# A change to a kernel

A Trainium2 kernel in raw Bass. Each change is traced through the code before it is run; then its result is given, and at the end why.

## The inputs

From the reference program:

~~~python
D_MODEL = 1024
BATCH = 1
SEQ = 512
DEPTH = 2
EPS = 1e-6
ROPE_THETA = 500000.0
Q_BLOCK = 128
D_FF = 2816
NEG_BIG = -1e30
FORCE_SCORE = 1e9
A_HEADS = 6
A_Q_RANK = 192
A_KV_RANK = 128
A_NOPE = 64
A_ROPE = 32
A_V = 64
B_HEADS = 6
B_KV_GROUPS = 2
B_HPG = B_HEADS // B_KV_GROUPS
B_DH = 64
B_ROT = B_DH // 4
CMP_LEN = 32
CMP_STRIDE = 16
SLC_LEN = 64
SLC_TOPN = 16
WINDOW = 512
C_HEADS = 4
C_DH = 32
C_ROT = C_DH // 4
MIX_WIDTH = A_HEADS * A_V + B_HEADS * B_DH + C_HEADS * 2 * C_DH
A_COLS = A_Q_RANK + A_KV_RANK + A_ROPE
B_COLS = B_HEADS * B_DH + 6 * B_KV_GROUPS * B_DH + 3 * B_HEADS
C_COLS = 3 * C_HEADS * 2 * C_DH
IN_COLS = A_COLS + B_COLS + C_COLS
DEPTH_2 = 1
D_MIX = D_MODEL
ATTN_HEAD_DIM = 64
ATTN_HEADS = (D_MIX // 2) // ATTN_HEAD_DIM
ATTN_WIDTH = ATTN_HEADS * ATTN_HEAD_DIM
DILATED_PATTERNS = ((128, 1), (512, 4), (2048, 16))
ALIBI_MAX_BIAS = 8.0
HGRN_KEY_DIM = 128
HGRN_VAL_DIM = 128
HGRN_HEADS = (D_MIX - ATTN_WIDTH) // HGRN_VAL_DIM
def setup_inputs(seed=0):
    out = dict(first_inputs(seed))
    for name, value in second_inputs(seed + 1).items():
        if name != "x":
            out[name + "_2"] = value
    return out
def setup_inputs(seed=0):
    import zlib
    import numpy as np
    out = dict(_drawn_inputs(seed))
    spreads = {}
    factors = {'ffn1_norm': 3.199,
     'mla_q_norm': 8.0,
     'mla_kv_norm': 5.676,
     'nsa_pe_k': 7.491,
     'diff_lk2': 2.71,
     'diff_sub_norm': 3.958,
     'ffn2_norm': 3.801,
     'norm1_w_2': 3.356,
     'attn_q_norm_w_2': 7.552,
     'attn_k_norm_w_2': 8.0,
     'hgrn_lb_fwd_2': 7.317,
     'hgrn_lb_bwd_2': 8.0,
     'hgrn_out_norm_w_2': 5.171,
     'norm2_w_2': 4.223}
    for name, (base, spread) in spreads.items():
        noise = np.random.default_rng([zlib.crc32(name.encode()), seed]).standard_normal(out[name].shape)
        drawn = base * np.exp(spread * noise) if base else spread * noise
        out[name] = jnp.asarray(drawn.astype(out[name].dtype))
    for name, factor in factors.items():
        out[name] = (out[name] * factor).astype(out[name].dtype)
    return out
~~~

## The kernel

This version passes the check below. Parts that the changes do not touch are left out, as marked.

~~~python
import math
import numpy as np
import concourse.bass as bass
from concourse import mybir
F32 = mybir.dt.float32
F32R = mybir.dt.float32r
BF16 = mybir.dt.bfloat16
I32 = mybir.dt.int32
ALU = mybir.AluOpType
ACT = mybir.ActivationFunctionType
AX = mybir.AxisListType
P = 128
D = 1024
T = 512
LAYERS = 2
KC = D // P
NT = T // P
D_FF = 2816
FFN_ITEMS = D_FF // P
# ... lines 20 to 22 left out
A_HEADS, A_QR, A_NOPE, A_ROPE = 6, 192, 64, 32
A_DK = A_NOPE + A_ROPE
B_GROUPS, B_HPG, B_DH = 2, 3, 64
B_HEADS = B_GROUPS * B_HPG
B_ROT = B_DH // 4
CMP_LEN, CMP_STRIDE = 32, 16
# ... lines 29 to 42 left out
SLOTS = 4
ITEM = 3 * D
WCOLS = ITEM // KC
MOE_SLOTS = 8
MIX_ITEMS = 12
# ... lines 48 to 50 left out
SECOND_OUT = FEATURE_ITEMS + TOKEN_ITEMS
# ... lines 52 to 55 left out
COL_FFN1, COL_MIX, COL_FFN2 = 0, 16, 32
# ... lines 57 to 64 left out
SPREAD_AT = COL_DK + 1
ROW_LAM = 0
# ... lines 67 to 73 stand in the diff
C_IOTA = C_INV + 3
N_CONST = C_IOTA + CAP
# ... lines 76 to 78 left out
def constants():
    c = np.zeros((P, N_CONST), np.float32)
    c[:, C_ID:C_ID + P] = np.eye(P)
    for b in range(2):
# ... lines 83 to 93 stand in the diff
    c[:, C_ROWM] = p >= CMP_LEN - 1
    for n, (period, first, rot) in enumerate(((P, 64, A_ROPE), (64, 0, B_ROT), (32, 0, C_ROT))):
        inv = (1.0 / (np.float32(THETA) ** (np.arange(0, rot, 2, dtype=np.float32) / np.float32(rot)))).astype(np.float32)
        for b in range(0, P, period):
# ... lines 98 to 101 left out
    mult = np.zeros(dist.shape)
# ... lines 103 to 113 left out
        self.at, self.own, self.reg, self.rate, self.mark = {}, {}, None, {}, {}
# ... lines 115 to 119 left out
    def next(self, sem, n=1, lag=0):
        self.at[sem.name] = self.at.get(sem.name, 0) + n
        return self.value(sem, self.at[sem.name] - lag)
    def skip(self, sem, n=1):
        self.at[sem.name] = self.at.get(sem.name, 0) + n
# ... lines 125 to 127 left out
    def made(self, sem, lag=0):
# ... lines 129 to 139 left out
def program(nc, ffn_w, mix_w, second_w, moe_w, x_in, pos_in, cols_in, rows_in, const_in, const2_in, out):
# ... lines 141 to 151 left out
    ring = sb("ring", SLOTS * ITEM).rearrange("p (s n) -> p s n", s=SLOTS)
    mix = sb("mix", 18432)
    const = sb("const", N_CONST)
# ... lines 155 to 160 left out
    sq = sb("sq", 2 * T).rearrange("p (b n) -> p b n", b=2)
    rms = sb("rms", T)
    small = sb("small", 320)
    ones = sb("ones", P)
# ... lines 165 to 168 left out
    bank = [banks[:, b] for b in range(8)]
    def new(*names):
        made = [nc.alloc_semaphore(n) for n in names]
        return made if len(names) > 1 else made[0]
    consts_in, second_in, stored = new("consts_in", "second_in", "stored")
    gains_in, ones_ready, tables_ready = new("gains_in", "ones_ready", "tables_ready")
    chunk_in = [new(f"chunk_in{k}") for k in range(KC)]
    w_in = [new(f"w_in{s}") for s in range(SLOTS)]
# ... lines 177 to 179 left out
    step_dve, step_act, for_act, for_dve = new("step_dve", "step_act", "for_act", "for_dve")
    x_high, x_low, x_squared, x_summed = new("x_high", "x_low", "x_squared", "x_summed")
    sums_ready, mean_ready, root_ready = new("sums_ready", "mean_ready", "root_ready")
    gate_ready, gate_scaled = new("gate_ready", "gate_scaled")
    x2_squared, x2_summed, sums2_ready, x_final = new("x2_squared", "x2_summed", "sums2_ready", "x_final")
# ... lines 185 to 190 stand in the diff
    expert_up, expert_silu, expert_hid = new("expert_up", "expert_silu", "expert_hid")
    hid_turned, hid_copied, y_high = new("hid_turned", "hid_copied", "y_high")
    spread_turned, spread_copied = new("spread_turned", "spread_copied")
    piece_high, piece_split = new("piece_high", "piece_split")
    prod_ready, taken_act, taken_dve = new("prod_ready", "taken_act", "taken_dve")
    rot_ready, cos_done, rope_done = new("rot_ready", "cos_done", "rope_done")
# ... lines 197 to 220 left out
    cst = lambda at, n=1, r=slice(0, P): const[r, at:at + n]
# ... lines 222 to 225 left out
    QA, KA = chunks(0, 6), chunks(3072, 6)
    VA = view(6144, NT * 384, a=NT)
    CQ, CKV = chunks(7680, 2), chunks(8704, 1)
    QB, KB = chunks(9216, 3), view(10752, 4 * 544, a=4)
# ... lines 230 to 232 left out
    QC, KCc = chunks(14248, 2), chunks(15272, 2)
    VC = view(16296, NT * 256, a=NT)
    MORE, QUERY_RMS = view(17320, T), view(17832, T)
    KEYS, WIDE = slice(0, T), slice(T, T + CMP_LEN)
    THIRDS_HI = rounded("thirds_hi", "prob", 0, 6 * T).rearrange("p (b n) -> p b n", b=3)
    LAM, CB = small[:, 0:4], small[:, 4:8]
    MIXED_HI, MIXED_LO = h_lo, h_hi
    SILU, GU = chunks(0, 2), chunks(1024, 2)
    parts = rounded("ffn_parts", "mix", 2048, 14336)
    W_UP = parts[:, 0:8192].rearrange("p (b s n) -> p b s n", b=2, s=2)
    W_DOWN = parts[:, 8192:12288].rearrange("p (b s n) -> p b s n", b=2, s=2)
    SQUARES, SQ_SUM = [mix[:, 0:T], mix[:, 2 * T:3 * T], mix[:, 3 * T:4 * T]], mix[:, T:2 * T]
    FFN_X = [(h_hi, h_lo, parts[:, 12288:14336].rearrange("p (b s n) -> p b s n", b=2, s=2)),
             (rounded("x_parts_high", "prob", 0, KC * T).rearrange("p (k t) -> p k t", k=KC),
              rounded("x_parts_low", "mix", 14336, KC * T).rearrange("p (k t) -> p k t", k=KC),
              rounded("ffn_hidden", "h_lo", 0, 4 * T).rearrange("p (b s n) -> p b s n", b=2, s=2))]
    OUT_HI = [rounded(f"out_hi{n}", "mix", at, D).rearrange("p (k n) -> p k n", k=KC) for n, at in enumerate((7680, 10752, 11776))]
# ... lines 250 to 256 left out
    COS = [table[:, 1024 * n:1024 * n + 512] for n in range(3)]
    SIN = [table[:, 1024 * n + 512:1024 * n + 1024] for n in range(3)]
# ... lines 259 to 281 left out
    TOKENS_HI = [rounded("token_cols0", "mix", 16384, 4 * T), rounded("token_cols1", "prob", 0, 4 * T)]
# ... lines 283 to 324 left out
    def job(terms, p0, rows_, n, dst, scale=None, need=(), free=0, add=False, piece=None):
# ... lines 326 to 328 left out
    def mixer_jobs(b):
        r = []
        def feature(item, c0, m, dst, scale=None):
            at = sum(j["piece"] is not None for j in r)
            cut = lambda a: a[:, (b + item) % SLOTS].rearrange("p (k n) -> p k n", k=KC)[:, :, c0:c0 + m]
            hi = THIRDS_HI[:, (at + 1) % 3][:, 0:KC * m].rearrange("p (k n) -> p k n", k=KC)
            lo = cut(ring_lo)
            r.append(job([t for k in range(KC) for t in in_parts(hi[:, k], lo[:, k], h_hi[:, k], h_lo[:, k])], 0, m, T,
                         [(slice(0, m), dst)], scale, piece=dict(item=b + item, first=c0 == 0, raw=cut(ring), hi=hi, lo=lo)))
        feature(0, 0, 128, CQ[:, 0])
        feature(0, 128, 114, CQ[0:114, 1])
        feature(0, 242, 128, CKV[:, 0])
        for j in range(3):
            feature(1, P * j, P, KB[:, j, KEYS])
        for j in range(3):
            feature(2, P * j, P, QB[:, j], B_DH ** -0.5)
        w = ring[:, (b + MLA_ITEM) % SLOTS, :]
        uq = w[:, 0:1152].rearrange("p (k n) -> p k n", k=2)
        for m in range(A_HEADS):
            r.append(job([(uq[:, 0, 96 * m:96 * m + 96], CQ[:, 0]), (uq[0:96, 1, 96 * m:96 * m + 96], CQ[0:96, 1])],
                         0, 96, T, [(slice(0, 96), QA[0:96, m])], A_DK ** -0.5))
        for m in range(0, A_HEADS, 2):
            r.append(job([(w[:, 1152 + 64 * m:1280 + 64 * m], CKV[:, 0])], 0, P, T,
                         [(slice(64 * e, 64 * e + 64), KA[0:64, m + e]) for e in range(2)]))
        for i in range(NT):
            r.append(job([(CKV[:, 0, i * P:(i + 1) * P], w[:, 1536:1920])], 0, P, 384, [(slice(0, P), VA[:, i])]))
        feature(6, 0, P, KB[:, 3, KEYS])
        for j in range(2):
            feature(6, P + P * j, P, CQ[:, j])
        for j in range(2):
            feature(7, P * j, P, QC[:, j], C_DH ** -0.5)
        feature(7, 256, P, KCc[:, 0])
        feature(8, 0, P, KCc[:, 1])
        for j in range(2):
            feature(8, P + P * j, P, CQ[:, j])
        for n in (2, 5, 8, 21, 24, 27):
            r[n]["free"] = 1
        return r
    def mixed_out(b, his=OUT_HI, values=[(MIXED_HI[:, k, :], MIXED_LO[:, k, :]) for k in range(KC)]):
        r = []
        for q in range(KC):
            item, c0, width = b + q // 3, P * (q % 3), 384 if q < 6 else 256
            cut = lambda a: a[:, item % SLOTS, 0:KC * width].rearrange("p (k n) -> p k n", k=KC)[:, :, c0:c0 + P]
            hi, lo = his[q % len(his)], cut(ring_lo)
            r.append(job([t for k in range(KC) for t in in_parts(hi[:, k], lo[:, k], *values[k])], 0, P, T, x[:, q],
                         add=True, free=int(q in (2, 5, 7)), piece=dict(item=item, first=c0 == 0, raw=cut(ring), hi=hi, lo=lo)))
        return r
    def second_out(b):
        return mixed_out(b, WEIGHTS_HI, list(zip(SECOND_HI, SECOND_LO)))
    SECOND_FEATURES = [X[:, j] for X in (QD, KD, ZF, ZB, HQ) for j in range(4)]
    SECOND_TOKENS = [V[:, :, c:c + 256] for V in (GG, VI, VD) for c in (0, 256)]
    FEATURES = len(SECOND_FEATURES)
    def second_jobs(b):
        r = []
        for f, dst in enumerate(SECOND_FEATURES):
            item, c0, width = b + f // 3, P * (f % 3), 384 if f < 18 else 256
            cut = lambda a: a[:, item % SLOTS, 0:KC * width].rearrange("p (k n) -> p k n", k=KC)[:, :, c0:c0 + P]
            hi, lo = THIRDS_HI[:, f % 3][:, 0:D].rearrange("p (k n) -> p k n", k=KC), cut(ring_lo)
            r.append(job([t for k in range(KC) for t in in_parts(hi[:, k], lo[:, k], h_hi[:, k, :], h_lo[:, k, :])], 0, P, T, dst,
                         free=int(f % 3 == 2 or f == FEATURES - 1), piece=dict(item=item, first=c0 == 0, raw=cut(ring), hi=hi, lo=lo)))
        for n, dst in enumerate(SECOND_TOKENS):
            item = b + FEATURE_ITEMS + n
            cut = lambda a: a[:, item % SLOTS, 0:KC * 256].rearrange("p (k n) -> p k n", k=KC)
            hi, lo = TOKENS_HI[n % 2].rearrange("p (k n) -> p k n", k=KC), cut(ring_lo)
# ... lines 393 to 397 left out
    def two(sides, to, first=True, last=True, gate=(None, None), bias=None):
        return dict(tiles=[t for t, _ in sides], vs=[v for _, v in sides], to=to, first=first, last=last, gate=gate, bias=bias, at=0)
    def in_order(pairs):
        at = -1
        for u in pairs:
            at += u["first"]
            u["at"] = at
        return pairs
    def causal(q, k, v):
        return [dict(q=q[:, i * P:(i + 1) * P], k=k[:, 0:(i + 1) * P], n=(i + 1) * P, mask=(tri16, i * P),
                     blocks=i + 1, rows=P) for i in range(NT)], [v(j) for j in range(NT)]
    def mixer_pairs():
# ... lines 410 to 417 left out
        for j in range(B_HPG):
            gates = lambda w: [[GATE[:, i, 3 * (g * B_HPG + j) + w:3 * (g * B_HPG + j) + w + 1] for i in range(NT)] for g in range(B_GROUPS)]
            half = [slice(64 * g, 64 * g + 64) for g in range(B_GROUPS)]
            r.append(two([([dict(q=QB[s, j, i * P:(i + 1) * P], k=KCMP[s, :], n=N_CMP, mask=(cmp16(i), 0), blocks=1, rows=N_CMP)
                            for i in range(NT)], [VCMP[0:N_CMP, g, :]]) for g, s in enumerate(half)], 3 + j, True, False, gates(0)))
# ... lines 423 to 431 stand in the diff
            sides = []
            for m in (2 * n, 2 * n + 1):
                s = slice(64 * (m % 2), 64 * (m % 2) + 64)
                sides.append(([dict(q=QD[s, n, i * P:(i + 1) * P], k=KD[s, n], n=T, mask=None, blocks=NT, rows=P) for i in range(NT)],
# ... lines 436 to 444 left out
    def normed_pairs(pairs, a, lag):
        u = pairs_done(pairs, a, lag)
        return u if u is not None and u["to"] >= 6 else None
    HB = view(16384, 2 * 896, a=2)
# ... lines 449 to 469 stand in the diff
    projected = lambda n: n if n < 9 else n - len(LATENT_JOBS)
# ... lines 471 to 483 left out
    per_layer = 2 * FFN_ITEMS + MIX_ITEMS
# ... lines 485 to 495 left out
    for l in range(LAYERS):
        released += [release(down_split, 1) for n in range(FFN_ITEMS)]
        jobs = mixer_jobs(0)
# ... lines 499 to 508 left out
    def _(sp):
        def load(n, src):
            if n >= SLOTS:
                sp.wait_ge(*released[n - SLOTS])
            sp.dma_start(ring[:, n % SLOTS, :], src).then_inc(w_in[n % SLOTS], 16)
        def load_loop(n, src, trips):
            with sp.Fori(1, 1 + trips) as i:
                for r in range(SLOTS):
                    done, v = released[n + r]
                    each = released[n + r + 1][1] - v
                    sp.wait_ge(done, (i - 1) * (SLOTS * each) + v)
                    sp.dma_start(ring[:, (n + r) % SLOTS, :],
                                 src[bass.ds(i * SLOTS + r, 1)].rearrange("a p n -> (a p) n")).then_inc(w_in[(n + r) % SLOTS], 16)
        def load_ffn(n, src):
            for r in range(2 if n == 0 else 0, SLOTS):
                load(n + r, src[r])
            load_loop(n, src, FFN_TRIPS)
# ... lines 526 to 535 stand in the diff
        for l in range(LAYERS):
            b = l * per_layer
            load_ffn(b, ffn_w[2 * l])
            for r in range(MIX_ITEMS):
                load(b + FFN_ITEMS + r, mix_w[l, r])
            load_ffn(b + FFN_ITEMS + MIX_ITEMS, ffn_w[2 * l + 1])
        for r in range(SECOND_ITEMS):
            if r == SECOND_ITEMS - 1:
                sp.wait_ge(attended, LAYERS + 1)
            load(base_second + r, second_w[r])
        STEPS = MOE_SLOTS // 2
        def up_loads(j, src):
            if j < len(MOE_PAIR):
                sp.dma_start(MOE_PAIR[j][:, 0:4096], src[:, 0:4096]).then_inc(up_in[j], 16)
# ... lines 550 to 587 left out
    def _(pool):
        c = Count()
        pool.memset(ones, 1.0).then_inc(ones_ready, 1)
        pool.wait_ge(ones_ready, 1)
        def mixer_inputs(b):
            pieces_ = [j["piece"] for j in mixer_jobs(b) if j["piece"]]
            turns, done = turned_pairs(), c.at.get(rope_done.name, 0)
            def low(*list_):
                for n in list_:
                    q = pieces_[n]
                    pool.wait_ge(piece_high, c.next(piece_high))
                    pool.wait_ge(cos_done, c.made(cos_done))
# ... lines 600 to 606 stand in the diff
                    pool.tensor_tensor(X, X, cos, ALU.mult).then_inc(cos_done, c.one(cos_done))
            low(0, 1)
            low(2, 3, 4, 5, 6)
            if b == FFN_ITEMS:
# ... lines 611 to 614 left out
            pool.wait_ge(rope_done, done + 1)
            for m in range(A_HEADS):
                last = pool.tensor_copy(KA[64:96, m], CQ[64:96, 1])
# ... lines 618 to 638 stand in the diff
                if lows and a in LOWS_AT:
# ... lines 640 to 646 left out
        def out_low(q):
            pool.wait_ge(piece_high, c.next(piece_high))
            pool.tensor_tensor(q["lo"], q["raw"], q["hi"].bitcast(F32), ALU.subtract).then_inc(piece_split, 1)
        def up_low(base, n):
            w, s = ring[:, (base + n) % SLOTS, 0:2048], W_UP[:, n % 2]
            pool.wait_ge(w_high, c.next(w_high))
            pool.tensor_tensor(s[:, 1], w, s[:, 0].bitcast(F32), ALU.subtract).then_inc(up_split, 1)
        def down_low(base, n):
            w, s = ring[:, (base + n) % SLOTS, 2048:3072], W_DOWN[:, n % 2]
# ... lines 656 to 662 stand in the diff
            for j in mixed_out(b)[len(LOWS_AT):]:
                out_low(j["piece"])
            up_low(base, 0)
            up_low(base, 1)
            down_low(base, 0)
        def ffn(base):
            for n in range(SLOTS):
                up_low(base, n + 2)
                down_low(base, n + 1)
            with pool.Fori(0, FFN_TRIPS) as i:
                c.loop(i, {w_high: 2 * SLOTS})
                for r in range(SLOTS):
                    up_low(base, r + 2)
                    down_low(base, r + 1)
                c.looped(FFN_TRIPS)
            for n in range(SLOTS * (FFN_TRIPS + 1), FFN_ITEMS - 1):
                if n + 2 < FFN_ITEMS:
                    up_low(base, n + 2)
                down_low(base, n + 1)
# ... lines 682 to 693 left out
            pool.tensor_tensor(q["lo"], q["raw"], q["hi"].bitcast(F32), ALU.subtract).then_inc(piece_split, 1)
# ... lines 695 to 708 left out
        for m in range(H_HEADS):
            for n, w in enumerate(LEVELS):
# ... lines 711 to 713 left out
                for d in range(2):
# ... lines 715 to 719 left out
                    pool.tensor_tensor(DD[d][:, n % 2].rearrange("p (i j w) -> p i j w", i=NT, w=2 * w), v,
                                       v[:, :, :, r:r + 1].to_broadcast([P, NT, 64 // w, 2 * w]), ALU.subtract).then_inc(diff_ready, 1)
# ... lines 722 to 728 left out
    def _(act):
        c = Count()
# ... lines 731 to 740 stand in the diff
                act.wait_ge(chunk_in[k], 16)
            else:
                act.wait_ge(after, c.next(after))
            act.activation(hi[:, k], x[:, k], ACT.Copy, scale=col(gain + k)).then_inc(x_high, 1)
# ... lines 745 to 753 left out
        def ffn_start(base, gain, after):
# ... lines 755 to 763 stand in the diff
            down_high(base, 0)
        def mixed(b, base, gain):
            lows = [j["piece"] for j in mixed_out(b)]
            done = c.at.get(prod_ready.name, 0)
            def high(n):
# ... lines 769 to 772 left out
                act.activation(q["hi"], q["raw"], ACT.Copy).then_inc(piece_high, 1)
# ... lines 774 to 791 left out
        def ffn(base):
            def silu(n):
                act.wait_ge(gate_scaled, c.next(gate_scaled))
                act.activation(SILU[:, n % 2], SILU[:, n % 2], ACT.Silu).then_inc(silu_ready, 1)
            def next_up_high(n):
                act.wait_ge(up_ready, c.next(up_ready))
                up_high(base, n)
            for n in range(SLOTS):
                silu(n)
                next_up_high(n + 2)
# ... lines 802 to 810 stand in the diff
                for r in range(SLOTS):
                    silu(r)
                    next_up_high(r + 2)
                    down_high(base, r + 1)
                c.looped(FFN_TRIPS)
            for n in range(SLOTS * (FFN_TRIPS + 1), FFN_ITEMS):
                silu(n)
                if n + 2 < FFN_ITEMS:
                    next_up_high(n + 2)
                else:
                    c.skip(up_ready)
                if n + 1 < FFN_ITEMS:
                    down_high(base, n + 1)
        def attention(pairs, PT, highs=(), behind=None):
            steps = NT * len(pairs)
            turns, sums = c.at.get(pT_ready.name, 0), c.at.get(pv_ready.name, 0)
# ... lines 827 to 1170 left out
    def _(pe):
        c = Count()
        mm = nc.tensor.matmul
# ... lines 1174 to 1176 left out
        def first_pair(outs, parts, hi, lo, ready, sums=True):
# ... lines 1178 to 1190 left out
        def arrived(n):
            pe.wait_ge(w_in[n % SLOTS], c.next(w_in[n % SLOTS], 16))
        def transposed(src):
            for q in range(KC):
                pe.wait_ge(fold_copied, c.next(fold_copied, 1, lag=2))
                for i in range(NT):
# ... lines 1197 to 1203 stand in the diff
            rope0 = c.at.get(rope_done.name, 0)
            for n in range(3):
                c.skip(w_in[(b + n) % SLOTS], 16)
            def taken(n):
                if n in LATENT_JOBS:
                    pe.wait_ge(taken_act, act0 + n - LATENT_JOBS[0] + 1)
                else:
                    pe.wait_ge(taken_dve, dve0 + projected(n) + 1)
            def product(*list_):
                for n in list_:
                    j = jobs[n]
                    if j["piece"]:
                        pe.wait_ge(piece_split, c.next(piece_split))
                    if n > 3:
                        taken(n - 4)
# ... lines 1219 to 1231 stand in the diff
                    pe.wait_ge(cmp_copied, c.next(cmp_copied))
                if t == 2:
                    pe.wait_ge(values_act, c.next(values_act, 2, lag=1))
                if t == 3:
                    pe.wait_ge(values_dve, c.next(values_dve, 2, lag=1))
# ... lines 1237 to 1242 left out
            product(2, 3)
            for g, s in enumerate(mla_groups(l)):
                for k, (v, squares) in enumerate(s["src"]):
# ... lines 1246 to 1268 stand in the diff
            pe.wait_ge(rope_done, rope0 + 2)
# ... lines 1270 to 1281 left out
            for g in range(B_GROUPS):
                mm(bank[6][64 * g:64 * g + 64, 64:64 + N_CMP], w[0][0:64, 2048:2112], HID[0:64, g], start=True, stop=True)
# ... lines 1284 to 1315 stand in the diff
            def terms(n, at):
# ... lines 1317 to 1348 left out
        def second_inputs(b):
            jobs = second_jobs(b)
            act0, dve0 = c.at.get(taken_act.name, 0), c.at.get(taken_dve.name, 0)
            def taken(n):
                if n < FEATURES:
                    pe.wait_ge(taken_dve, dve0 + n + 1)
                else:
                    pe.wait_ge(taken_act, act0 + n - FEATURES + 1)
# ... lines 1357 to 1426 left out
        def attention(pairs, PT, early=None):
# ... lines 1428 to 1472 left out
            for a in range(steps + VALUES + 9):
# ... lines 1474 to 1484 left out
                if u:
                    pe.wait_ge(o_squared, c.next(o_squared))
                    mm(bank[4 + u["at"] % 2], cst(C_BLK, P), QC[:, u["to"] - 6], start=True, stop=True).then_inc(o_sums, 1)
# ... lines 1488 to 1490 left out
            c.skip(o_mean, len(normed))
# ... lines 1492 to 1497 stand in the diff
            meet(pe, c, "pe")
            mixed(b + OUT_ITEM)
            ffn(b + MIX_ITEMS, *FFN_X[1])
# ... lines 1501 to 1504 left out
        for m in range(H_HEADS):
            for n, w in enumerate(LEVELS):
                pe.wait_ge(lvl_ready, c.next(lvl_ready))
                pe.wait_ge(lvl_put, c.next(lvl_put, 1, lag=2))
# ... lines 1509 to 1542 left out
        outs, taken = second_out(base_second + SECOND_OUT), c.at.get(taken_dve.name, 0)
# ... lines 1544 to 1651 left out
        def experts_down(n):
            pe.wait_ge(hid_copied, c.next(hid_copied))
            pe.wait_ge(down_in[n % 4], c.next(down_in[n % 4], EXPERT_LANDED[n % 4]))
            for s in range(2):
                for e in range(2):
                    half = slice(64 * e, 64 * e + 64)
# ... lines 1658 to 1693 left out
    def _(dve):
        c = Count()
        V = nc.vector
        def step(ins):
            ins.then_inc(step_dve, c.one(step_dve))
            dve.wait_ge(step_dve, c.made(step_dve))
# ... lines 1700 to 1708 stand in the diff
            for part in TWO_PI:
                step(V.scalar_tensor_tensor(ang, rnd, -part, ang, ALU.mult, ALU.add))
            step(V.tensor_scalar(tmp, ang, math.pi / 2, None, ALU.add))
            step(V.tensor_scalar(rnd, tmp, math.pi, -2 * math.pi, ALU.is_gt, ALU.mult))
# ... lines 1713 to 1719 stand in the diff
            V.tensor_copy(mask16[:, 2 * P:], cst(C_CMP, NT * N_CMP))
        def x_rest(gain, hi, lo, *list_):
            for k in list_:
                dve.wait_ge(x_high, c.next(x_high))
                V.scalar_tensor_tensor(lo[:, k], x[:, k], col(gain + k), hi[:, k].bitcast(F32), ALU.mult, ALU.subtract).then_inc(x_low, 1)
# ... lines 1725 to 1734 left out
        def second_inputs():
# ... lines 1736 to 1751 left out
            def head_scale(j):
                dve.wait_ge(head_root, j + 1)
                step(V.reciprocal(HEAD_RMS[j % 2], HEAD_RMS[j % 2]))
                X = SECOND_FEATURES[j]
# ... lines 1756 to 1785 left out
        def mixer_inputs(l):
            jobs, turns = mixer_jobs(0), turned_pairs()
            done, turned_ = c.at.get(prod_ready.name, 0), c.at.get(values_turned.name, 0)
            lam_init = 0.8 - 0.6 * math.exp(-0.3 * l)
            def take(*list_):
                for n in list_:
# ... lines 1792 to 1795 left out
                        dve.wait_ge(values_turned, turned_ + VALUE_JOBS.index(n) - 1)
# ... lines 1797 to 1809 stand in the diff
                dve.wait_ge(values_turned, turned_ + t + 1)
# ... lines 1811 to 1816 left out
            V.tensor_copy(KB[:, 0:2, WIDE], cols[:, pe0:pe0 + 2 * CMP_LEN].rearrange("p (a n) -> p a n", a=2)).then_inc(tails_ready, 1)
# ... lines 1818 to 1820 left out
            V.tensor_reduce(LAM[:, 0:2], lp.rearrange("p (a n) -> p a n", a=2), AX.X, ALU.add).then_inc(for_act, 1)
# ... lines 1822 to 1827 left out
            for g in groups:
                dve.wait_ge(mla_root, c.next(mla_root))
                step(V.reciprocal(g["rms"], g["rms"]))
# ... lines 1831 to 1846 stand in the diff
            take(22)
# ... lines 1848 to 1860 stand in the diff
            step(V.tensor_tensor(LAM[:, 2:3], LAM[:, 0:1], LAM[:, 1:2], ALU.subtract))
            V.tensor_scalar(LAM[:, 3:4], LAM[:, 2:3], -1.0, -lam_init, ALU.mult, ALU.add)
            dve.wait_ge(for_dve, c.next(for_dve))
            step(V.tensor_scalar(GATE, GATE, 1.0, None, ALU.add))
# ... lines 1865 to 1874 stand in the diff
            take(30)
            take_values(3)
            c.skip(prod_ready, len(jobs))
# ... lines 1878 to 1883 left out
        def hidden_parts(n, hidden):
# ... lines 1885 to 1888 left out
            V.tensor_tensor(g[:, 1], GU[:, n % 2], g[:, 0].bitcast(F32), ALU.subtract).then_inc(gu_ready, c.one(gu_ready))
        def add_down(scale):
            for q in range(KC):
# ... lines 1892 to 1898 stand in the diff
                hidden_parts(n + 1, hidden)
# ... lines 1900 to 1905 stand in the diff
            for n in range(SLOTS):
                both(n)
                if n < len(aside):
                    aside[n]()
            with dve.Fori(0, FFN_TRIPS) as i:
                c.loop(i, {gate_ready: SLOTS, silu_ready: SLOTS, up_ready: SLOTS, gu_ready: SLOTS, down_ready: SLOTS * KC,
                           down_used: SLOTS * KC, step_dve: 2 * SLOTS})
                for r in range(SLOTS):
                    both(r)
                c.looped(FFN_TRIPS)
            gate_part(FFN_ITEMS - 1)
            hidden_parts(FFN_ITEMS - 1, hidden)
            add_down(0.5)
            add_down(0.5)
# ... lines 1920 to 1929 left out
        def attention(pairs, PT, factor=1.0, gain=None, behind=None):
            steps = NT * len(pairs)
            sums, turns = c.at.get(pv_ready.name, 0), c.at.get(pT_ready.name, 0)
# ... lines 1933 to 1972 left out
            for a in range(steps + VALUES + 9):
# ... lines 1974 to 1987 left out
                    V.tensor_scalar(rms, bank[4 + u["at"] % 2], 1.0 / (64 * factor ** 2), EPS / factor ** 2, ALU.mult, ALU.add).then_inc(o_mean, 1)
                    c.skip(o_done)
                for part in range(NT):
                    u = normed_pairs(pairs, a, 6 + part)
                    if u:
                        if part == 0:
                            dve.wait_ge(o_root, c.next(o_root))
                        cut = slice(P * part, P * part + P)
# ... lines 1996 to 2001 left out
                if u:
                    dve.wait_ge(o_high, c.next(o_high))
                    V.tensor_tensor(MIXED_LO[:, u["to"]], KCc[:, u["to"] - 6], MIXED_HI[:, u["to"]].bitcast(F32), ALU.subtract).then_inc(o_done, 1)
            c.skip(pT_ready, 2 * steps)
# ... lines 2006 to 2017 stand in the diff
            if m < H_HEADS:
# ... lines 2019 to 2035 left out
        for m in range(H_HEADS):
# ... lines 2037 to 2043 left out
            def product(n):
                w, at = LEVELS[n], n % 2
                for d in range(2):
                    dve.wait_ge(decay_ready, c.next(decay_ready))
                    if w > 1:
                        V.tensor_tensor(halves(LEVEL_KEYS[:, at], w)[d], halves(k[d], w)[d], halves(EE[0][:, at], w)[d], ALU.mult)
                V.tensor_tensor(LEVEL_QUERIES[:, at], q, rms if w == 1 else EE[1][:, at], ALU.mult).then_inc(lvl_ready, 1)
# ... lines 2051 to 2217 left out
    ffn_w = np.stack([units(a[f"ffn{f}_wg"][l], a[f"ffn{f}_wu"][l], a[f"ffn{f}_wd"][l]) for l in range(LAYERS) for f in (1, 2)])
# ... lines 2219 to 2276 left out
    const, const2 = constants()
    arrays = dict(
        ffn_w=ffn_w, mix_w=np.stack(mixes), second_w=second, moe_w=moe_w,
# ... lines 2280 to 2288 left out
~~~

## The check

Each version is built for the chip and then run in the instruction-level simulator with its race detector on. The run must end, and the outputs must be finite and agree with the reference within bounds. A version can fail by a data race, a semaphore race, a deadlock, NaN or inf, wrong values, a read of memory that it has not written, or a refusal by the build. The simulator fills memory that was never written with NaN and refuses most reads of bytes that still belong to an earlier tile.

## Change 1, to the kernel above

~~~diff
--- before.py
+++ after.py
@@ -67,7 +67,7 @@
 ROW_OUT = LAYERS * 4 * C_DH
 N_ROWS = ROW_OUT + H_DK + 56
 C_ID, C_BLK, C_TRI = 0, 128, 256
-C_RA, C_RB, C_RC = 384, 512, 640
+C_SIGN, C_RC = 384, 640
 C_CMP = 768
 C_ROWM = C_CMP + NT * N_CMP
 C_INV = C_ROWM + 1
@@ -83,11 +83,10 @@
         c[64 * b:64 * b + 64, C_BLK + 64 * b:C_BLK + 64 * b + 64] = 1
     p = np.arange(P)
     c[:, C_TRI:C_TRI + P] = np.where(p[None, :] <= p[:, None], 0, NEG)
-    for at, period, first, half in ((C_RA, P, 64, 16), (C_RB, 64, 0, 8), (C_RC, 32, 0, 4)):
+    for n, (period, first, half) in enumerate(((P, 64, 16), (64, 0, 8), (32, 0, 4))):
+        c[:, C_SIGN + n] = 1
         for b in range(0, P, period):
-            for i in range(half):
-                c[b + first + half + i, at + b + first + i] = -1
-                c[b + first + i, at + b + first + half + i] = 1
+            c[b + first:b + first + half, C_SIGN + n] = -1
     for i in range(NT):
         last = np.arange(N_CMP) * CMP_STRIDE + CMP_LEN - 1
         c[:, C_CMP + i * N_CMP:C_CMP + (i + 1) * N_CMP] = np.where(last[None] <= (i * P + p)[:, None], 0, NEG)
@@ -185,6 +184,7 @@
     head_squared, head_sums, head_mean, head_root = new("head_squared", "head_sums", "head_mean", "head_root")
     column_ready, column_copied, gains_ready = new("column_ready", "column_copied", "gains_ready")
     forget_ready, forget_gated, log_ready = new("forget_ready", "forget_gated", "log_ready")
+    first_up_in = new("first_up_in")
     w_high, up_split, down_split = new("w_high", "up_split", "down_split")
     up_ready, silu_ready, gu_ready, down_ready, down_used = new("up_ready", "silu_ready", "gu_ready", "down_ready", "down_used")
     y_ready, y_copied = new("y_ready", "y_copied")
@@ -423,9 +423,9 @@
             for w in (1, 2):
                 r.append(two([causal(QB[s, j], KB[s, 1 + w], lambda t, g=g, w=w: VB[:, t, 128 * (w - 1) + 64 * g:128 * (w - 1) + 64 * g + 64])
                               for g, s in enumerate(half)], 3 + j, False, w == 2, gates(w)))
-        for n in range(A_HEADS // 2):
-            r.append(two([causal(QA[0:96, m], KA[0:96, m], lambda j, m=m: VA[:, j, 64 * m:64 * m + 64]) for m in (2 * n, 2 * n + 1)], n))
-        return in_order(r)
+        heads = [two([causal(QA[0:96, m], KA[0:96, m], lambda j, m=m: VA[:, j, 64 * m:64 * m + 64]) for m in (2 * n, 2 * n + 1)], n)
+                 for n in range(A_HEADS // 2)]
+        return in_order(heads[:1] + r + heads[1:])
     def dilated_pairs():
         r = []
         for n in range(E_HEADS // 2):
@@ -449,21 +449,22 @@
     OUT_BANKS = (0, 1, 6, 7, 4, 5, 3, 1)
     HIGHS_AT, LOWS_AT = (57, 59, 61), (58, 60, 62)
     def row_of(pairs, a):
-        return a % NT
+        return NT - 1 - a % NT if a < NT else a % NT
     def mla_groups(l):
         a = COL_MLAQ + 2 * l
         return [dict(src=[(CQ[:, 0], sq[:, 0]), (CQ[0:64, 1], sq[0:64, 1])], gain=[col(a), col(a + 1, slice(0, 64))], rms=QUERY_RMS, width=A_QR),
                 dict(src=[(CKV[:, 0], MORE)], gain=[col(COL_MLAKV + l)], rms=MORE, width=128)]
+    SWAPPED = [[(i + half) % (2 * half) if i < 2 * half else i for i in range(32)] for half in (16, 8, 4)]
     def turned_pairs():
         s, a = slice(64, 96), slice(0, 96)
-        r = [(CQ[s, 1], const[s, C_RA + 64:C_RA + 96], 0, 1)]
-        r += [(KB[:, j, KEYS], cst(C_RB, P), 1, 3 + j) for j in (0, 2)]
-        r += [(QB[:, j], cst(C_RB, P), 1, 6 + j) for j in range(3)]
-        r += [(QA[a, m], const[a, C_RA:C_RA + 96], 0, 9 + m) for m in range(A_HEADS)]
-        r += [(KB[:, 3, KEYS], cst(C_RB, P), 1, 22)]
-        r += [(X, cst(C_RC, P), 2, 25 + n) for n, X in enumerate((QC[:, 0], QC[:, 1], KCc[:, 0], KCc[:, 1]))]
+        r = [(CQ[s, 1], 0, 1)]
+        r += [(KB[:, j, KEYS], 1, 3 + j) for j in (0, 2)]
+        r += [(QB[:, j], 1, 6 + j) for j in range(3)]
+        r += [(QA[a, m], 0, 9 + m) for m in range(A_HEADS)]
+        r += [(KB[:, 3, KEYS], 1, 22)]
+        r += [(X, 2, 25 + n) for n, X in enumerate((QC[:, 0], QC[:, 1], KCc[:, 0], KCc[:, 1]))]
         cut = lambda t, X: t[X.start_partition():X.start_partition() + X.shape[0], :]
-        return [(X, R, cut(COS[k], X), cut(SIN[k], X), n) for X, R, k, n in r]
+        return [(X, SWAPPED[k], cut(COS[k], X), cut(SIN[k], X), n) for X, k, n in r]
     TURNED_VALUES = [VB[:, :, 0:P], VB[:, :, P:2 * P], VC[:, :, 0:P], VC[:, :, P:2 * P]]
     VALUE_JOBS = (23, 24, 29, 30)
     LATENT_JOBS = range(9, 22)
@@ -526,10 +527,11 @@
             for r in range(SLOTS * (FFN_TRIPS + 1), FFN_ITEMS):
                 load(n + r, src[r])
         sp.dma_start(cols, cols_in).then_inc(gains_in, 16)
-        load(0, ffn_w[0, 0])
+        sp.dma_start(ring[:, 0, 0:2048], ffn_w[0, 0][:, 0:2048]).then_inc(first_up_in, 16)
         for k in range(KC):
             sp.dma_start(x[:, k], x_in[:, k]).then_inc(chunk_in[k], 16)
         load(1, ffn_w[0, 1])
+        sp.dma_start(ring[:, 0, 2048:ITEM], ffn_w[0, 0][:, 2048:ITEM]).then_inc(w_in[0], 16)
         sp.dma_start(mix[:, 16384:16384 + T].bitcast(I32), pos_in).then_inc(consts_in, 16)
         for dst, src in ((rows, rows_in), (const, const_in)):
             sp.dma_start(dst, src).then_inc(consts_in, 16)
@@ -600,7 +602,7 @@
                     pool.tensor_tensor(q["lo"], q["raw"], q["hi"].bitcast(F32), ALU.subtract).then_inc(piece_split, 1)
             def cosine(*list_):
                 for n in list_:
-                    X, R, cos, sin, job_ = turns[n]
+                    X, swap, cos, sin, from_ = turns[n]
                     pool.wait_ge(piece_split, c.next(piece_high, 0))
                     pool.wait_ge(cos_done, c.made(cos_done))
                     pool.wait_ge(rot_ready, c.next(rot_ready))
@@ -618,21 +620,21 @@
             last.then_inc(key_copied, 1)
             pool.wait_ge(key_copied, c.next(key_copied))
             low(8)
-            cosine(2, 3, 4)
-            low(9, 10, 11)
-            cosine(5, 6, 7)
-            low(12)
+            cosine(2, 3, 4, 5, 6, 7)
+            low(9)
             cosine(8, 9)
-            low(13)
+            low(10)
             cosine(10, 11)
-            low(14)
+            low(11, 12)
             cosine(12)
+            low(13, 14)
+            cosine(13)
             low(15)
-            cosine(13)
+            cosine(14)
             low(16)
-            cosine(14)
+            cosine(15)
             low(17)
-            cosine(15, 16)
+            cosine(16)
             c.skip(rope_done, len(turns))
         def attention(pairs, lows=()):
             for a in range(NT * len(pairs)):
@@ -656,7 +658,11 @@
             pool.wait_ge(w_high, c.next(w_high))
             pool.tensor_tensor(s[:, 1], w, s[:, 0].bitcast(F32), ALU.subtract).then_inc(down_split, 1)
         def ffn_start(base):
-            up_low(base, 0)
+            if base:
+                up_low(base, 0)
+            else:
+                c.skip(w_high)
+                pool.wait_ge(up_split, 1)
             up_low(base, 1)
             down_low(base, 0)
         def mixed(b, base):
@@ -731,10 +737,15 @@
         def arrived(n):
             act.wait_ge(w_in[n % SLOTS], c.next(w_in[n % SLOTS], 16))
         def up_high(base, n):
-            arrived(base + n)
+            if base + n:
+                arrived(base + n)
+            else:
+                act.wait_ge(first_up_in, 16)
             act.activation(W_UP[:, n % 2, 0], ring[:, (base + n) % SLOTS, 0:2048], ACT.Copy).then_inc(w_high, 1)
         def down_high(base, n):
             act.wait_ge(down_ready, c.next(down_ready, KC, lag=2 * KC))
+            if base + n == 0:
+                arrived(0)
             act.activation(W_DOWN[:, n % 2, 0], ring[:, (base + n) % SLOTS, 2048:3072], ACT.Copy).then_inc(w_high, 1)
         def x_part(k, gain, hi, after=None):
             if after is None:
@@ -755,9 +766,11 @@
             up_high(base, 0)
             if base:
                 act.wait_ge(up_ready, c.next(up_ready, 0))
-            up_high(base, 1)
+                up_high(base, 1)
             for k in range(KC):
                 x_part(k, gain, h_hi, after)
+            if base == 0:
+                up_high(base, 1)
             for k in range(KC):
                 x_square(k)
             x_root()
@@ -802,9 +815,10 @@
                 down_high(base, n + 1)
                 if base == 0 and n == SLOTS - 1:
                     for m in range(3):
-                        for part in (SIN, COS):
-                            act.wait_ge(for_act, c.next(for_act))
-                            last = act.activation(part[m], part[m], ACT.Sin)
+                        act.wait_ge(for_act, c.next(for_act))
+                        act.activation(SIN[m], SIN[m], ACT.Sin, scale=cst(C_SIGN + m))
+                        act.wait_ge(for_act, c.next(for_act))
+                        last = act.activation(COS[m], COS[m], ACT.Sin)
                     last.then_inc(tables_ready, 1)
             with act.Fori(0, FFN_TRIPS) as i:
                 c.loop(i, {gate_scaled: SLOTS, up_ready: SLOTS, down_ready: SLOTS * KC, **{s: 16 for s in w_in}})
@@ -1197,7 +1211,7 @@
                     last = nc.tensor.transpose(bank[4 + q % 2][:, P * i:P * i + P], src(q, i), ident)
                 last.then_inc(fold_ready, 1)
         def mixer_inputs(l, b):
-            jobs, turns = mixer_jobs(b), turned_pairs()
+            jobs = mixer_jobs(b)
             if l == 0:
                 pe.wait_ge(consts_in, 48)
             act0, dve0 = c.at.get(taken_act.name, 0), c.at.get(taken_dve.name, 0)
@@ -1219,13 +1233,6 @@
                     for k, (w, r) in enumerate(j["terms"]):
                         last = mm(bank[n % 4][0:j["rows"], 0:j["n"]], w, r, start=k == 0, stop=k == len(j["terms"]) - 1)
                     last.then_inc(prod_ready, 1)
-            def rotate(*list_):
-                for n in list_:
-                    X, R, cos, sin, from_ = turns[n]
-                    taken(from_)
-                    pe.wait_ge(rope_done, c.next(rope_done, 1, lag=2))
-                    p0, r = X.start_partition(), X.shape[0]
-                    mm(bank[4 + n % 2][p0:p0 + r, :], R, X, start=True, stop=True).then_inc(rot_ready, 1)
             def turn_values(t):
                 taken(VALUE_JOBS[t])
                 if t == 0:
@@ -1246,23 +1253,15 @@
                     pe.wait_ge(mla_squared, c.next(mla_squared))
                     last = mm(bank[6 + g], ones[0:squares.shape[0], :], squares, start=k == 0, stop=k == len(s["src"]) - 1)
                 last.then_inc(mla_sums, 1)
-            product(4)
-            rotate(0, 1)
-            product(5)
+            product(4, 5)
             pe.wait_ge(mla_mean, c.next(mla_mean, 2))
             for i in range(NT):
                 last = nc.tensor.transpose(bank[6][:, 32 * i:32 * i + 18], CQ[96:114, 1, P * i:P * i + P], ident[96:114, 96:114])
             last.then_inc(gate_turned, 1)
-            product(6)
-            rotate(2)
-            product(7)
-            rotate(3)
-            product(8)
-            rotate(4)
+            product(6, 7, 8)
             pe.wait_ge(mla_normed, c.next(mla_normed, 3))
             arrived(b + MLA_ITEM)
             product(*range(9, 22))
-            rotate(5)
             w = [ring[:, (b + CMP_ITEM + part) % SLOTS, :] for part in range(2)]
             for part in range(2):
                 arrived(b + CMP_ITEM + part)
@@ -1284,32 +1283,20 @@
             for g in range(B_GROUPS):
                 last = mm(bank[7][0:N_CMP, 64 + 64 * g:128 + 64 * g], HID[64:128, g], w[1][64:128, 2048:2112], start=True, stop=True)
             last.then_inc(cmp_ready, 1)
-            rotate(6, 7)
-            product(23)
-            rotate(8, 9)
-            product(24)
-            rotate(10, 11)
-            product(25)
-            rotate(12)
+            product(23, 24, 25)
             turn_values(0)
             product(26)
             turn_values(1)
-            rotate(13)
-            product(27)
-            rotate(14)
-            product(28)
-            rotate(15)
-            product(29)
-            rotate(16)
-            product(30)
+            product(27, 28, 29, 30)
             turn_values(2)
             turn_values(3)
+            c.skip(rope_done, len(turned_pairs()))
             c.skip(taken_act, len(LATENT_JOBS))
             c.skip(taken_dve, len(jobs) - len(LATENT_JOBS))
             for n in range(6, 9):
                 c.skip(w_in[(b + n) % SLOTS], 16)
         def mixed(b):
-            jobs, order = mixed_out(b), (6, 7, 3, 4, 5, 0, 1, 2)
+            jobs, order = mixed_out(b), (0, 6, 7, 3, 4, 5, 1, 2)
             freed, taken = c.at.get(o_done.name, 0), c.at.get(taken_dve.name, 0)
             exps = c.at.get(probs_ready.name, 0)
             steps = NT * len(mixer_pairs())
@@ -1492,6 +1479,8 @@
             c.skip(o_done, 1 + pairs[-1]["at"])
         for l in range(LAYERS):
             b = l * per_layer
+            if l == 0:
+                pe.wait_ge(ones_ready, 1)
             ffn(b, *FFN_X[0])
             b += FFN_ITEMS
             mixer_inputs(l, b)
@@ -1700,9 +1689,6 @@
         posf, ang, rnd, tmp = (mix[:, 16384 + T * n:16384 + T * n + T] for n in range(4))
         def rope_tables(n):
             s, k = SIN[n], COS[n]
-            if n == 0:
-                dve.wait_ge(consts_in, 48)
-                step(V.tensor_copy(posf, posf.bitcast(I32)))
             step(V.tensor_scalar(ang, posf, cst(C_INV + n), None, ALU.mult))
             step(V.tensor_scalar(rnd, ang, 1 / (2 * math.pi), ROUND, ALU.mult, ALU.add))
             step(V.tensor_scalar(rnd, rnd, -ROUND, None, ALU.add))
@@ -1713,7 +1699,9 @@
             step(V.tensor_tensor(tmp, tmp, rnd, ALU.add))
             V.tensor_scalar(s, ang, SIN_MAX, -SIN_MAX, ALU.min, ALU.max).then_inc(for_act, 1)
             V.tensor_scalar(k, tmp, SIN_MAX, -SIN_MAX, ALU.min, ALU.max).then_inc(for_act, 1)
-        def masks():
+        def positions():
+            dve.wait_ge(consts_in, 48)
+            step(V.tensor_copy(posf, posf.bitcast(I32)))
             V.tensor_tensor(G12, cols[:, COL_FINAL:COL_FINAL + KC], cols[:, COL_N1:COL_N1 + KC], ALU.mult).then_inc(gains_ready, 1)
             V.tensor_copy(ident16, ident)
             V.tensor_copy(tri16, cst(C_TRI, P))
@@ -1797,13 +1785,27 @@
                     for r, dst in jobs[n]["dst"]:
                         V.scalar_tensor_tensor(dst, bank[n % 4][r, 0:jobs[n]["n"]], jobs[n]["scale"] or 1.0, rms[r, :],
                                                ALU.mult, ALU.mult).then_inc(taken_dve, 1)
+            act0, dve0 = l * len(LATENT_JOBS), l * (len(jobs) - len(LATENT_JOBS) + KC)
+            turn0 = l * len(turns)
+            def swapped(n):
+                X = turns[n][0]
+                return sq[X.start_partition():X.start_partition() + X.shape[0], n % 2]
+            def spin(*list_):
+                for n in list_:
+                    from_ = turns[n][4]
+                    if from_ in LATENT_JOBS:
+                        dve.wait_ge(taken_act, act0 + from_ - LATENT_JOBS[0] + 1)
+                    else:
+                        dve.wait_ge(taken_dve, dve0 + projected(from_) + 1)
+                    if n > 1:
+                        dve.wait_ge(rope_done, turn0 + n - 1)
+                    V.stream_shuffle(swapped(n), turns[n][0], turns[n][1]).then_inc(rot_ready, 1)
             def rope(*list_):
                 for n in list_:
-                    X, R, cos, sin, from_ = turns[n]
-                    p0, r = X.start_partition(), X.shape[0]
-                    t = sq[p0:p0 + r, n % 2]
-                    dve.wait_ge(rot_ready, c.next(rot_ready))
-                    step(V.tensor_tensor(t, bank[4 + n % 2][p0:p0 + r, :], sin, ALU.mult))
+                    X, swap, cos, sin, from_ = turns[n]
+                    t = swapped(n)
+                    dve.wait_ge(rot_ready, turn0 + n + 1)
+                    step(V.tensor_tensor(t, t, sin, ALU.mult))
                     dve.wait_ge(cos_done, c.next(cos_done))
                     V.tensor_tensor(X, X, t, ALU.add).then_inc(rope_done, 1)
             def take_values(t):
@@ -1831,16 +1833,28 @@
                 for (v, squares), gain in zip(g["src"], g["gain"]):
                     V.scalar_tensor_tensor(v, v, gain, g["rms"][0:v.shape[0], :], ALU.mult, ALU.mult).then_inc(mla_normed, 1)
             take(4)
+            spin(0, 1)
             rope(0, 1)
             take(5)
+            spin(2)
             dve.wait_ge(gate_turned, c.next(gate_turned))
             V.tensor_copy(GATE, bank[6][:, 0:P].rearrange("p (i n) -> p i n", i=NT)[:, :, 0:18]).then_inc(gate_copied, 1)
             take(6)
+            spin(3)
             rope(2)
             take(7)
+            spin(4)
             rope(3)
             take(8)
+            spin(5)
             rope(4, 5)
+            spin(6, 7)
+            rope(6)
+            spin(8)
+            rope(7)
+            spin(9)
+            rope(8, 9)
+            spin(10, 11)
             dve.wait_ge(cmp_ready, c.next(cmp_ready))
             for g in range(B_GROUPS):
                 V.tensor_copy(CB[:, g:g + 1], bank[6 + g][:, 32:33]).then_inc(cmp_bias, 1)
@@ -1848,13 +1862,13 @@
             dve.wait_ge(cmp_ready, c.next(cmp_ready))
             V.tensor_copy(KCMP, bank[6][:, 64:64 + N_CMP])
             V.tensor_copy(VCMP[0:N_CMP], bank[7][0:N_CMP, 64:192].rearrange("p (a n) -> p a n", a=2)).then_inc(cmp_copied, 1)
-            rope(6, 7)
+            rope(10, 11)
+            spin(12)
             take(23)
-            rope(8, 9)
+            rope(12)
             take(24)
-            rope(10, 11)
             take(25)
-            rope(12)
+            spin(13)
             take(26)
             take_values(1)
             dve.wait_ge(for_dve, c.next(for_dve))
@@ -1865,10 +1879,13 @@
             step(V.reciprocal(GATE, GATE))
             g0 = GATE[:, 0, 0:3 * B_HEADS:3]
             V.tensor_scalar(g0, g0, cst(C_ROWM), None, ALU.mult)
+            spin(14)
             rope(13)
             take(27)
+            spin(15)
             rope(14)
             take(28)
+            spin(16)
             rope(15)
             take(29)
             rope(16)
@@ -1892,7 +1909,10 @@
                 dve.wait_ge(down_ready, c.next(down_ready))
                 dve.wait_ge(down_used, c.made(down_used, lag=KC - 1))
                 V.scalar_tensor_tensor(x[:, q], bank[4 + q % 4], scale, x[:, q], ALU.mult, ALU.add).then_inc(down_used, c.one(down_used))
-        def ffn(gain, hi, lo, hidden, rest=True, aside=()):
+        def ffn(base, gain, hi, lo, hidden, rest=True, aside=()):
+            if not base:
+                dve.wait_ge(w_high, 1)
+                V.tensor_tensor(W_UP[:, 0, 1], ring[:, 0, 0:2048], W_UP[:, 0, 0].bitcast(F32), ALU.subtract).then_inc(up_split, 1)
             def both(n):
                 gate_part(n + 1)
                 add_down(0.5)
@@ -1900,6 +1920,8 @@
             if rest:
                 x_rest(gain, hi, lo, *range(KC))
                 x_sum(*range(1, KC))
+            if not base:
+                positions()
             x_scale()
             gate_part(0)
             hidden_parts(0, hidden)
@@ -2006,12 +2028,13 @@
             c.skip(pv_ready, steps)
         for l in range(LAYERS):
             lam_init = 0.8 - 0.6 * math.exp(-0.3 * l)
-            ffn(COL_FFN1 + 8 * l, *FFN_X[0], aside=() if l else (lambda: rope_tables(0), lambda: rope_tables(1), lambda: rope_tables(2), masks))
+            ffn(l * per_layer, COL_FFN1 + 8 * l, *FFN_X[0],
+                aside=() if l else (lambda: rope_tables(0), lambda: rope_tables(1), lambda: rope_tables(2)))
             mixer_inputs(l)
             meet(dve, c, "dve")
             attention(mixer_pairs(), turned_keys(l * per_layer + FFN_ITEMS + MIX_ITEMS), 1.0 - lam_init, col(COL_SUB + l))
             mixed(COL_FFN2 + 8 * l, *FFN_X[1][0:2])
-            ffn(COL_FFN2 + 8 * l, *FFN_X[1], rest=False)
+            ffn(l * per_layer + FFN_ITEMS + MIX_ITEMS, COL_FFN2 + 8 * l, *FFN_X[1], rest=False)
         second_inputs()
         meet(dve, c, "dve")
         def gates(m):
~~~

### Trace

**1. Hunks in order.**
- Constants: `C_RA, C_RB` become `C_SIGN` (columns 384 to 386). Rotation matrices become -1/+1 columns.
- New semaphore `first_up_in`.
- `mixer_pairs` returns `heads[:1] + r + heads[1:]`; `row_of` reverses the rows for `a < NT`.
- `SWAPPED` masks; `turned_pairs` carries a mask in place of a matrix.
- SP: item 0 of ring slot 0 arrives as columns 0:2048 (`first_up_in`) and 2048:3072 (`w_in[0]`).
- Pool: `low`/`cosine` reordered; `ffn_start` hands split 0 to the vector queue.
- ACT: `up_high`, `down_high`, `ffn_start` order, Sin with a per-partition scale.
- PE: `rotate` (banks 4, 5) removed, `rope_done` skipped, output order changed, `ones_ready` wait added.
- DVE: `positions`, `spin`, the new `rope`, split 0 in `ffn`.

**2. Is the sign right?** The old matrix had `c[b + first + half + i, at + b + first + i] = -1`, and a matmul computes `lhsT.T @ rhs`. Row `first+i` therefore received -X[first+half+i], and row `first+half+i` received +X[first+i]. The new columns hold -1 on `first:first+half` and +1 elsewhere. ScalarE computes func(scale·in + bias), so `scale=cst(C_SIGN + m)` gives -sin on the first half. Signs agree.

**3. Do the masks stay inside a quadrant?** Half 16 swaps all 32 lanes: the A rotary rows 64 to 95 are one quadrant. Half 8 swaps lanes 0 to 15: the B rows are 0 to 15 and 64 to 79. Half 4 swaps lanes 0 to 7 in every quadrant, matching period 32. Extra swaps, such as rows 0 to 63 of `QA[0:96]`, meet an angle whose frequency entry should be zero. The filling lines are partly left out, but the old cosine product needed cosine 1 there too. Every swapped row is written: the QA jobs write 0:96, and job 1 writes CQ rows 0 to 113. Source and destination start on the same partition, and both are in SBUF.

**4. First item.** ACT `up_high(0,0)` waits `first_up_in` 16, reads columns 0:2048 and raises `w_high` to 1. The eight `x_part` calls wait `chunk_in`. `up_high(0,1)` waits `w_in[1]` and makes 2. `down_high(0,0)` calls `arrived(0)`, so `w_in[0]` is 16 before columns 2048:3072 are read, and makes 3. Item 4 in slot 0 then waits for 32, as its `c.next` is the second. `base + n == 0` occurs nowhere else.

Pool skips `w_high` 1, waits `up_split` 1, then takes 2 for `up_low(1)` and 3 for `down_low(0)`. Can two engines' increments of `up_split` mix? `pool.wait_ge(up_split, 1)` stands before Pool's own increment, so value 1 belongs to DVE alone. DVE's `dve.wait_ge(w_high, 1)` orders its reads of the ring and of W_UP half 0. Item 4's reload waits the first `down_split`, which follows Pool's wait, so DVE's ring read has finished.

**5. Who orders `ones` for PE?** Previously Pool's first split came after its memset. Now split 0 is DVE's. `pe.wait_ge(ones_ready, 1)` before the first `ffn` closes that.

**6. Tables.** `positions` waits `consts_in` 48 and converts `posf` through `step`; the three asides follow. Mix columns 16384 up to 18432 lie beyond `ffn_parts`, which ends at 16384. The consts DMAs wait on no release, so no cycle arises. ACT takes `for_act` in the order sine, cosine, matching DVE. Its read of `C_SIGN` follows DVE's constants wait through `for_act`.

**7. `spin` and `rope` on `sq`.** `spin(n)` writes slot n%2 after `rope_done >= turn0 + n - 1`, which means rope n-2 has finished. Trips:
- `spin(2)` needs 1, after `rope(0, 1)`.
- `spin(8)` needs 7, after `rope(6)`; `spin(9)` needs 8, after `rope(7)`.
- `spin(12)` needs 11, after `rope(10, 11)`.
- `spin(14)` needs 13, after `rope(12)`; `spin(16)` needs 15, after `rope(14)`.

None waits for a later instruction of its own queue. `rope` waits `rot_ready` turn0+n+1 before reading the shuffled bytes and steps before the add. This matters because the Trainium skill's VectorE page says the DRAIN does not protect a same-engine read after write. Pool multiplies X by cosine only after `rot_ready`, so the shuffle has read X; DVE adds after `cos_done`.

**8. Bases in layer 1.** There are 31 jobs and 13 latent ones, so `taken_dve` rises 18 plus 8 from the output: dve0 = 26. act0 = 13 and turn0 = 17. PE's skips give the same numbers. Job 22 projects to 9, and `spin(12)` follows `take(22)`.

**9. Does the Pool order deadlock?** Eighteen pieces exist: piece 9 is job 22, pieces 12 to 14 are jobs 25 to 27, piece 17 is job 30. DVE's `rope(8, 9)` before its compressed-key wait needs `cosine(8, 9)`, hence `low(9)`, hence ACT's high part 9. Could that high part wait for the `cmp_bias` that DVE has yet to give? The old order ran `low(9, 10, 11)` before `cosine(5)`, and DVE's old `rope(4, 5)` also preceded that bias. Since that version ran, high parts 9 to 11 come without it.

`rope(12)` needs `low(12)` after `take(23)`; old `rope(8)` at that spot needed the same. `rope(13)` needs `low(14)`, formerly `low(15)`. `rope(14)` needs `low(15)`, `rope(15)` `low(16)`, `rope(16)` `low(17)`, whose third is that of job 27, already taken. `spin(13)` to `spin(16)` follow takes 25 to 28. No cycle.

**10. Waits lost with `rotate`.** They guarded banks 4 and 5, which this phase no longer writes, and ordered X for PE. Compression still waits `rope_done` rope0+2, and `product(8)` still waits job 4. `c.skip(rope_done, 17)` restores PE's count.

**11. Attention order.** The `to` sequence becomes 0, 6, 7, 3, 4, 5, 1, 2, matching PE's `order`, assuming the hidden C pairs lead `r` as the old order tuple implies. With sixteen pairs (the four C ones are inferred) B ends at step 55 rather than 51. Does `HIGHS_AT` 57 overwrite live keys? The write at 57 goes to mix 7680, which is CQ. KB (10752 to 12927) is hit only at 59 and 61, when ACT should have taken the scores of step 55; that loop's body is left out. `row_of` still permutes 3, 2, 1, 0 for the first pair only. Its callers are left out.

**12. Forecast.** No fault was found on the printed lines. The riskiest new access is the shuffle into `sq`, closed by `dve.wait_ge(rope_done, turn0 + n - 1)` and `dve.wait_ge(rot_ready, turn0 + n + 1)`. Residual doubt lies in hidden attention code under the new pair and row order. The version is expected to pass.

Verdict before the run: it passes the check (chance of passing: 77 in 100).

### Result

The version passed the check. It also gave the right result on a Trainium2 chip.

## Why change 1 passed

A near version failed with a data race:

~~~text
RaceCondition: Single-core race (core 0)
READ(ones) without proper synchronization with prior op WRITE(ones) which is Pool instruction #5, but this READ is only synchronized with Pool instructions through #4.
Prior Instruction I-578 :  PL Memset out=[dt.float32@ones_set:[[128, 128], [1, 128]]] mode=Const constant=1065353216  update:S[ones_ready]++1
Current Instruction I-4349 :  PE Matmult wait:S[x_summed]>=7 out=[dt.float32@banks_set+3584:[[4096, 128], [1, 512]]] in=[dt.float32@mix_set+512:[[18432, 128], [1, 512]], dt.float32@ones_set:[[128, 128], [1, 128]]] start_tensor_calc=True stop_tensor_calc=True tile_size=(128, 128) tile_position=(0, 0)  update:S[sums_ready]++1
~~~

From that version to this one:

~~~diff
--- before.py
+++ after.py
@@ -1480,4 +1480,6 @@
         for l in range(LAYERS):
             b = l * per_layer
+            if l == 0:
+                pe.wait_ge(ones_ready, 1)
             ffn(b, *FFN_X[0])
             b += FFN_ITEMS
@@ -1919,4 +1921,6 @@
                 x_rest(gain, hi, lo, *range(KC))
                 x_sum(*range(1, KC))
+            if not base:
+                positions()
             x_scale()
             gate_part(0)
@@ -2026,5 +2030,5 @@
             lam_init = 0.8 - 0.6 * math.exp(-0.3 * l)
             ffn(l * per_layer, COL_FFN1 + 8 * l, *FFN_X[0],
-                aside=() if l else (positions, lambda: rope_tables(0), lambda: rope_tables(1), lambda: rope_tables(2)))
+                aside=() if l else (lambda: rope_tables(0), lambda: rope_tables(1), lambda: rope_tables(2)))
             mixer_inputs(l)
             meet(dve, c, "dve")
~~~

The easiest break was in who makes the first half-split. Before the change, Pool's `up_low(base, 0)` raised `up_split` first, behind `pool.wait_ge(ones_ready, 1)`. Any PE wait on that value therefore also ordered the memset of `ones`. That this is the wait PE relied on is likely, because `first_pair`'s body is not printed.

The change gives split 0 to DVE: `V.tensor_tensor(W_UP[:, 0, 1], ...).then_inc(up_split, 1)`, behind `dve.wait_ge(w_high, 1)`. That chain runs SP, ACT, DVE and never passes Pool's memset. `x_summed`, also DVE's, carries nothing from it either.

The new `pe.wait_ge(ones_ready, 1)` before PE's first `ffn` restores the order. The near version lacks it, and the message names the pair: PE `Matmult` I-4349, waiting `x_summed` >= 7, reads `ones` against Pool `Memset` I-578. PE is "only synchronized with Pool instructions through #4", while the memset is #5.

The other lines that differ move `positions()`, which waits on `consts_in` and orders nothing with Pool's memset. The rule comes from the message: a read on one engine must be ordered after another engine's write by a wait chain that reaches that write.

The trace in hindsight. The forecast was right. Step 5 decided it: it saw that "split 0 is DVE's" and named the `ones_ready` wait, which is exactly what the near version lacks. Step 12 ranked the `sq` shuffle as riskiest; the `spin` counts recount correctly.

The counts hold: 31 jobs, 13 latent, 18 pieces, 17 turns, dve0 = 26, and B ending at step 55 rather than 51.

Step 11 rested on a guess (four C pairs leading) and on left-out attention and `row_of` callers. Step 9 rested on the old order for ACT's unseen high parts, and step 10 on unseen bank use in value turning. The pass settles those doubts for this program in the simulator, and the chip run gave the right result.

To carry over. When a change moves the first increment of a shared semaphore to another engine, list what else the old engine had written before that increment, such as a constant set by memset. Check that each reader still has a wait chain reaching that write.
